# A change to a kernel

A Trainium2 kernel in raw Bass. Each change is traced through the code before it is run; then its result is given, and at the end why.

## The inputs

From the reference program:

~~~python
D_MODEL = 1024
BATCH = 1
SEQ = 1024
DEPTH = 2
DEC_BATCH = 8
DEC_SEQ = 8
PAST_LEN = 4096
PAGE_SIZE = 128
F32 = jnp.float32
EPS = 1e-6
N_EVEN = (DEPTH + 1) // 2
N_ODD = DEPTH // 2
GLA_HEADS = 4
GLA_DK = 64
GLA_DV = 128
GLA_RANK = 16
GLA_TAU = 16.0
GLA_CHUNK = 64
GLA_QK = GLA_HEADS * GLA_DK
GLA_VW = GLA_HEADS * GLA_DV
MLA_HEADS = 8
MLA_NOPE = 64
MLA_ROPE = 32
MLA_V = 64
MLA_QK = MLA_NOPE + MLA_ROPE
MLA_VW = MLA_HEADS * MLA_V
Q_LORA = 384
KV_LORA = 256
ROPE_THETA = 10000.0
Q_BLOCK = 128
EVEN_SPLITS = (GLA_QK, GLA_QK, GLA_VW, GLA_VW, GLA_RANK, Q_LORA, KV_LORA, MLA_ROPE, MLA_VW)
EVEN_IN = sum(EVEN_SPLITS)
EVEN_MIX = GLA_VW + MLA_VW
D_RNN = 1280
RNN_BLOCKS = 10
RNN_BW = D_RNN // RNN_BLOCKS
CONV_W = 4
LRU_C = 8.0
kernel_name = 'hybrid_gla_mla_rglru_step'
~~~

The reference program's inputs, by name, type and shape:

~~~text
x_prompt: float32 [1, 1024, 1024]
x_sample: float32 [8, 8, 1024]
state_gla: float32 [1, 8, 4, 64, 128]
cache_ckv: float32 [1, 320, 128, 256]
cache_kr: float32 [1, 320, 128, 32]
state_rglru_h: float32 [1, 8, 1280]
state_rglru_conv: float32 [1, 8, 3, 1280]
page_table: int32 [8, 32]
ln_even: float32 [1, 1024]
w_in_even: float32 [1, 1024, 2736]
gla_w_f2: float32 [1, 16, 256]
gla_b_f: float32 [1, 256]
gla_out_norm: float32 [1, 128]
mla_q_norm: float32 [1, 384]
mla_kv_norm: float32 [1, 256]
mla_w_uq: float32 [1, 384, 768]
mla_w_ukv: float32 [1, 256, 1024]
mla_qh_norm: float32 [1, 96]
mla_kh_norm: float32 [1, 96]
w_out_even: float32 [1, 1024, 1024]
ln_odd: float32 [1, 1024]
w_in_odd: float32 [1, 1024, 2560]
conv_w: float32 [1, 4, 1280]
conv_b: float32 [1, 1280]
rg_w_a: float32 [1, 10, 128, 128]
rg_b_a: float32 [1, 1280]
rg_w_x: float32 [1, 10, 128, 128]
rg_b_x: float32 [1, 1280]
rg_lambda: float32 [1, 1280]
w_out_odd: float32 [1, 1280, 1024]
~~~

## The kernel

This version passes the check below. Parts that the changes do not touch are left out, as marked.

~~~python
from contextlib import ExitStack
import itertools
import numpy as np
import concourse.bass as bass
from concourse import mybir
F32 = mybir.dt.float32
F32R = mybir.dt.float32r
I32 = mybir.dt.int32
ALU = mybir.AluOpType
ACT = mybir.ActivationFunctionType
X = mybir.AxisListType.X
EPS = 1e-6
P = 128
DM = 1024
KC = DM // P
SEQ = 1024
NB, NT = 8, 8
NS = NB * NT
TOK = SEQ + NS
PT = SEQ // P
TILES = PT + 1
HG, DK, DV, RANK = 4, 64, 128, 16
# ... lines 23 to 25 left out
HM, NOPE, ROPE, VD = 8, 64, 32, 64
QKD = NOPE + ROPE
QL, KVL = 384, 256
# ... lines 29 to 36 left out
PAST, PAGE = 4096, 128
NPG = PAST // PAGE
GP = 4
# ... lines 40 to 43 left out
HQ = HM * NT
# ... lines 45 to 52 left out
def over(ap, axis, n):
    a = ap.unsqueeze(axis)
    shape = list(a.shape)
    shape[axis] = n
    return a.broadcast_to(shape)
class Steps:
    def __init__(self, sem):
        self.sem, self.n = sem, 0
# ... lines 61 to 66 left out
        self.nc, self.ctx, self.kept = nc, ctx, {}
# ... lines 68 to 73 left out
    def sem(self, name):
        handle = self.nc.alloc_semaphore(name=name, num=self.spare.pop(0) if self.spare else None)
        self.own.append(handle)
        return handle
# ... lines 78 to 93 left out
        for first, last in runs:
            self.nc.gpsimd.sem_clear(range(first, last))
    def sb(self, ctx, name, shape, dt=F32, side="left"):
        return ctx.enter_context(self.nc.sbuf_tensor(name, shape, dt, side=side))
    def ps(self, ctx, name, shape):
        return ctx.enter_context(self.nc.psum_tensor(name, shape, F32))
def constants_in_sbuf(c, d, even):
    nc = c.nc
    loaded, c.mhalf_made, c.first_in = c.sem("constants_loaded"), c.sem("mhalf_made"), c.sem("first_constants")
    todo, soon = [], []
    def table(ctx, name, shape, rows_of=False, at=todo):
# ... lines 105 to 108 left out
    c.ident = table(c.ctx, "ident", [P, P], at=soon)
    c.ln_odd = table(c.ctx, "ln_odd", [P, KC])
    c.ones = c.sb(c.ctx, "ones", [P, P])
# ... lines 112 to 131 left out
        step = c.dve_steps
# ... lines 133 to 137 left out
def split_high(act, high, whole):
    return act.activation(high, whole, ACT.Copy)
def split_low(dve, low, whole, high):
    return dve.tensor_tensor(low, whole, high.bitcast(F32), ALU.subtract)
def norm_project_even(c, d, src, constants_of, xh, xl, gla_in, qm, km, et):
# ... lines 143 to 146 left out
    RAW, PARTS, NX = 5, 9, 3
    Q, V, GA, FACQ, CK, GB = range(6)
    blocks = {V: (C_V, VW), Q: (C_Q, 512), FACQ: (C_FA, RANK + QL), GA: (C_GA, VW), CK: (C_CK, KVROW), GB: (C_GB, VW)}
    turn = list(blocks)
    with ExitStack() as ctx:
        raw = c.sb(ctx, "w_even", [P, RAW, 512])
        wh = c.sb(ctx, "w_even_high", [P, PARTS, 512], F32R)
        wl = c.sb(ctx, "w_even_low", [P, PARTS, 512], F32R)
# ... lines 155 to 172 left out
        x_in = [c.sem(f"norm_x_in{i}") for i in range(NX)]
        squares, roots, normed, turned, gained, x_high, x_low = (
            c.sem("norm_" + n) for n in ("squares", "roots", "normed", "turned", "gained", "high", "low"))
        v_in = [c.sem(f"v_weights_in{i}") for i in range(2)]
        w_in = [c.sem(f"even_w_in{i}") for i in range(RAW)]
        w_high, w_low, w_used = c.sem("even_w_high"), c.sem("even_w_low"), c.sem("even_w_used")
# ... lines 179 to 183 left out
        decay_in, floored, soft, summed = (c.sem("decay_" + n) for n in ("in", "floored", "soft", "summed"))
        mid_made, end_made, exped, scaled = (c.sem("decay_" + n) for n in ("mid", "end", "exped", "scaled"))
# ... lines 186 to 190 left out
        before = {u: n for n, (u, _, _) in enumerate(spilled)}
# ... lines 192 to 202 left out
        with nc.Block() as block:
            @block.sync
            def _(sp):
                def x(t):
                    if t >= NX:
                        sp.wait_ge(normed, t - NX + 1)
                    sp.dma_start(xs[t % NX][0:rows(t), :], src(t)).then_inc(x_in[t % NX], 16)
# ... lines 210 to 384 left out
            def _(act):
# ... lines 386 to 393 left out
                def norm(t):
# ... lines 395 to 397 left out
                    act.activation(xn[t % 2][0:rows(t), :], xs[t % NX][0:rows(t), :], ACT.Copy,
                                   scale=ri[0:rows(t), t:t + 1]).then_inc(normed, 1)
# ... lines 400 to 455 left out
                for u, (b, i) in enumerate(units):
# ... lines 457 to 468 left out
                    elif b == Q:
                        act.wait_ge(made, u + 1)
                        dst = qk[:, i, :]
                        scale = DK ** -0.5 if i < 2 else 1.0
# ... lines 473 to 517 left out
def gla(c, d, big, ga, v, qk, qm, km, et, cqk, lat):
    first_sem = len(c.own)
    nc = c.nc
    with ExitStack() as ctx:
# ... lines 522 to 527 left out
        S = c.sb(ctx, "S", [P, 4, 2, DV])
# ... lines 529 to 535 left out
        pa, pk = [z[:, 0:2, :] for z in pak], pak[0][:, 2:4, :].rearrange("p a n -> p (a n)")
# ... lines 537 to 557 left out
        with nc.Block() as block:
# ... lines 559 to 575 left out
            def _(pe):
# ... lines 577 to 599 left out
                def turn(t):
# ... lines 601 to 607 left out
                for t in range(PT):
                    scores(t + 1)
                    po = out_of(t)
# ... lines 611 to 632 left out
                po = out_of(PT)
# ... lines 634 to 680 left out
            def _(act):
                for t in range(TILES):
                    r = rows(t)
                    act.wait_ge(tile_in[t // 3], 96)
                    for i, (a, b) in enumerate(((0, QL), (QL, QL + KVL), (QL + KVL, QL + KVROW))):
                        n = (QL, KVL, QKD)[i]
                        c.act_steps(act, act.activation(csq[0:r, 0:b - a], cqk[0:r, t, a:b], ACT.Square,
                                                        scale=n ** -0.5, accum_out=lat[0:r, t, i:i + 1]))
# ... lines 689 to 693 left out
                    act.activation(sq[0:r, :].rearrange("p (a n) -> p a n", a=2),
                                   pos[0:r, t % 2, :, 0:2 * DV], ACT.Square,
                                   scale=DV ** -0.5).then_inc(o_squared, 1)
# ... lines 697 to 779 left out
def rotate(dve, step, out, x, a, b, rot, each=False):
# ... lines 781 to 787 left out
def mla_heads(c, d, cqk, lat, QT, QS, KT, VB):
    first_sem = len(c.own)
    nc = c.nc
    with ExitStack() as ctx:
# ... lines 792 to 818 left out
        with nc.Block() as block:
# ... lines 820 to 924 left out
            def _(dve):
# ... lines 926 to 941 left out
                for t in range(TILES):
                    r = rows(t)
                    qt, kt = q[0:r, t % 2], k[0:r, t % 2]
                    rq, rk = rqk[0:r, t % 2, 0, :], rqk[0:r, t % 2, 1, :]
# ... lines 946 to 970 left out
def prompt_attention(c, d, big, QT, KT, VB, gbT, wk, nmask):
# ... lines 972 to 977 left out
    parts, order = [[] for _ in units], []
# ... lines 979 to 998 left out
    with ExitStack() as ctx:
# ... lines 1000 to 1004 left out
        rden = c.sb(ctx, "att_rden", [P, PT * HM])
# ... lines 1006 to 1009 left out
        po = [c.ps(ctx, f"att_po{i}", [P, 4, P]) for i in range(2)]
        causal_in, gates_in = c.sem("att_causal_in"), c.sem("att_gates_in")
        scored, maxed, exped, inverted, spread = (c.sem("att_" + n) for n in ("scored", "maxed", "exped", "inverted", "spread"))
        turned, kept_act, kept_dve = c.sem("p_turned"), c.sem("p_kept_act"), c.sem("p_kept_dve")
        valued, weighed = c.sem("valued"), c.sem("weighed")
# ... lines 1015 to 1027 left out
        with nc.Block() as block:
# ... lines 1029 to 1035 left out
            def _(pe):
# ... lines 1037 to 1046 left out
                def turn(n):
# ... lines 1048 to 1116 left out
            def _(dve):
                step = c.dve_steps
                dve.wait_ge(causal_in, 16)
                def biggest(n):
# ... lines 1121 to 1164 left out
def page_queries(c, d, QS, wk, nmask, WQ, qhl, QR, M, ACC, table, rotp, cp, kr, pages_in):
    first_sem = len(c.own)
    nc = c.nc
    with ExitStack() as ctx:
# ... lines 1169 to 1175 left out
        p4 = c.ps(ctx, "pq_4", [P, 16, P])
# ... lines 1177 to 1186 left out
        with nc.Block() as block:
# ... lines 1188 to 1245 left out
            def _(act):
# ... lines 1247 to 1251 left out
                act.activation(krT[:, :], pc[0:ROPE, 2, :], ACT.Copy).then_inc(act_done, 1)
# ... lines 1253 to 1258 left out
            def _(dve):
                step = c.dve_steps
                dve.tensor_copy(rep[:, :, :, :], over(c.qs_tok[:, :, NOPE:], 2, GP)).then_inc(dve_done, 1)
# ... lines 1262 to 1276 left out
                dve.sem_inc(parts_made, 1)
# ... lines 1278 to 1283 left out
                dve.sem_inc(dve_done, 1)
# ... lines 1285 to 1288 left out
                dve.sem_inc(queries_split, 1)
# ... lines 1290 to 1297 left out
                step(dve, dve.tensor_reduce(M[:, 1:], pm[0:HQ, :].rearrange("p (b n) -> p b n", b=NB), X, ALU.max))
                dve.tensor_tensor(diag[:, :, :], over(c.ident[0:HQ, 0:HQ], 1, NB), over(M[:, 1:], 2, HQ), ALU.mult)\
                   .then_inc(dve_done, 1)
                dve.wait_ge(pe_done, 7)
                dve.tensor_tensor(sn[:, :, :].rearrange("p b n -> p (b n)"), sn[:, :, :].rearrange("p b n -> p (b n)"),
                                  psn[0:NS, :], ALU.subtract).then_inc(dve_done, 1)
                for b in range(NB):
                    dve.wait_ge(pe_done, 8 + b)
                    dve.tensor_copy(ACC[:, b + 1, :], bank(b)).then_inc(dve_done, 1)
# ... lines 1307 to 1313 stand in the diff
    NG = NB * U
    NPAGES = NG * GP
    R, KR, KQ, CS = CACHED, KEYS, 3, 3
    IN = 2 * GP * 16
    MAGIC = 0x5F3759DF
    WIDE = HM // 2 * NOPE
    Q4 = NPG // 4
    AT = {"key": 0, "guess": 1, "root": (2, 3, 5), "scale": (6, 7, 8, 9), "biggest": (10, 11, 12, 13), "turn": 15,
# ... lines 1322 to 1327 stand in the diff
        ka = c.sb(ctx, "ka", [P, GP, ROPE])
        kb = c.sb(ctx, "kb", [P, GP, ROPE])
        krr = c.sb(ctx, "krr_p", [P, 2, GP * ROPE])
        krT = c.sb(ctx, "krT", [P, 2, P])
        ch = c.sb(ctx, "latents_high", [P, CS, 2, P], F32R)
        cl = c.sb(ctx, "latents_low", [P, CS, 2, P], F32R)
        sq = c.sb(ctx, "sq_p", [P, 2, HM, NOPE])
        ksq = c.sb(ctx, "ksq", [P, KQ, GP, ROPE])
        ssr = c.sb(ctx, "ssr", [P, 2, NPG])
        ss = c.sb(ctx, "ss", [P, 2, NPG, HM])
        rk = c.sb(ctx, "rk_p", [P, 2, NPG, HM])
        ra = c.sb(ctx, "ra", [P, NPG, HM])
        s1 = c.sb(ctx, "s1", [P, 2, NPG, HQ])
        mg = c.sb(ctx, "mg", [P, NPG // 4, HQ])
        mt = c.sb(ctx, "mt", [HQ, 2])
        corr = c.sb(ctx, "corr", [HQ, 2])
        dg = c.sb(ctx, "dg", [HQ, HQ])
# ... lines 1345 to 1347 left out
        pk = [c.ps(ctx, f"pg_k{i}", [P, 2, 512]) for i in range(2)]
        prs = c.ps(ctx, "pg_r", [P, 512])
        po = c.ps(ctx, "pg_o", [P, 512])
        (rotated, kr_turned, krT_kept, roped, rope_added, turned, high_kept, low_kept, expanded, squared, scores_kept,
         summed, keys_summed, queries_in, mg_made, max_turned, diag_made, spread, corr_in, corr_made,
         shifted, exped, valued, values_kept, folded, added, prepared) = (
            c.sem("pg_" + n) for n in (
                "rotated", "kr_turned", "krT_kept", "roped", "rope_added", "turned", "high_kept", "low_kept",
                "expanded", "squared", "scores_kept", "summed", "keys_summed", "queries_in",
                "mg_made", "max_turned", "diag_made", "spread", "corr_in", "corr_made", "shifted", "exped", "valued",
                "values_kept", "folded", "added", "prepared"))
# ... lines 1359 to 1364 stand in the diff
            @block.sync
            def _(sp):
                for g in range(AHEAD, NG):
                    if g >= R:
# ... lines 1369 to 1374 stand in the diff
                step = c.pool_steps
                def queries(b):
                    if b >= 2:
                        pool.wait_ge(expanded, NPG * (b - 1))
                    pool.tensor_copy(WQ[:, b % 2].rearrange("p k s a n -> p (k s a) n")[:, :, WIDE:],
                                     qhl[:, b].rearrange("p k s (a n) -> p (k s a) n", a=2)).then_inc(queries_in, 1)
                def keys(g):
                    pool.wait_ge(pages_in[g % KR], IN * (g // KR + 1))
                    if g >= KQ:
                        pool.wait_ge(keys_summed, g - KQ + 1)
# ... lines 1385 to 1394 left out
                    pool.sem_inc(rotated, 1)
# ... lines 1396 to 1404 left out
            def _(pe):
                def turn_keys(g):
                    pe.wait_ge(rotated, g + 1)
                    if g >= 2:
                        pe.wait_ge(rope_added, g - 1)
                    pe.transpose(turned_keys, krr[:, g % 2, :], c.ident[:, :]).then_inc(kr_turned, 1)
                def turn(p):
                    g, j = p // GP, p % GP
                    if j == 0:
                        pe.wait_ge(pages_in[g % KR], IN * (g // KR + 1))
# ... lines 1415 to 1419 left out
                def rope(g):
                    pe.wait_ge(krT_kept, min(g + 2, NG))
                    if g >= 1:
                        pe.wait_ge(rope_added, g)
                    pe.matmul(prs[:, 0:GP * HQ], krT[:, g % 2, :], QR[:, g // U, :, :].rearrange("p g n -> p (g n)"),
                              start=True, stop=True).then_inc(roped, 1)
                def expand(p):
# ... lines 1427 to 1430 left out
                    if p >= 2:
                        pe.wait_ge(scores_kept, p - 1)
                    for a in range(2):
                        for m, (w, s) in enumerate(((ch, 0), (ch, 1), (cl, 0))):
                            for k in range(2):
                                mm = pe.matmul(pk[p % 2][:, a, 0:WIDE + HQ // 2], w[:, p % CS, k, :], WQ[:, b % 2, k, s, a, :],
                                               start=(m == 0 and k == 0), stop=(m == 2 and k == 1))
                    mm.then_inc(expanded, 1)
                def values(b, s):
# ... lines 1440 to 1446 stand in the diff
                                       start=(s == 0 and j < 2), stop=(s == U - 1 and j >= 2))
                    mm.then_inc(valued, 1)
                def after(b, l):
                    if l == AT["turn"]:
                        pe.wait_ge(mg_made, b + 1)
                        if b >= 1:
                            pe.wait_ge(added, b)
# ... lines 1454 to 1460 stand in the diff
                    if l == AT["fold"]:
                        pe.wait_ge(values_kept, b + 1)
                        pe.matmul(po[0:HQ, 0:KVL + 1], fold[:, :], av[:, :], start=True, stop=True).then_inc(folded, 1)
                turn(0)
                turn(1)
                for p in range(NPAGES + LAST):
                    if p + 2 < NPAGES:
# ... lines 1468 to 1480 left out
            def _(act):
# ... lines 1482 to 1491 left out
                def squares(p):
                    b, l = p // NPG, p % NPG
                    act.wait_ge(expanded, p + 1)
                    if p >= 2:
                        act.wait_ge(summed, p - 1)
                    act.activation(sq[:, p % 2, :, :].rearrange("p (a h) w -> p a (h w)", a=2), pk[p % 2][:, :, 0:WIDE],
                                   ACT.Square, scale=QKD ** -0.5).then_inc(squared, 1)
                    if l == 0 and b >= 2:
                        act.wait_ge(valued, U * (b - 1))
                    act.activation(s1[:, b % 2, l, :].rearrange("p (a n) -> p a n", a=2), pk[p % 2][:, :, WIDE:WIDE + HQ // 2],
                                   ACT.Copy).then_inc(scores_kept, 1)
                def after(b, l):
# ... lines 1504 to 1506 left out
                    if l in AT["exp"]:
                        i = AT["exp"].index(l)
                        act.wait_ge(shifted, 4 * b + i + 1)
                        act.activation(quarter(s1[:, b % 2], i), quarter(s1[:, b % 2], i), ACT.Exp).then_inc(exped, 1)
                    if l == AT["keep"]:
                        act.wait_ge(valued, U * (b + 1))
                        if b >= 1:
                            act.wait_ge(folded, b)
                        act.activation(av[:, :], po[:, 0:KVL + 1], ACT.Copy).then_inc(values_kept, 1)
# ... lines 1516 to 1529 left out
            def _(dve):
# ... lines 1531 to 1534 left out
                dve.sem_inc(prepared, 1)
                def low(p):
                    dve.wait_ge(high_kept, p + 1)
                    dve.tensor_tensor(cl[:, p % CS, :, :], pc[p % 2][:, :, :], ch[:, p % CS, :, :].bitcast(F32),
                                      ALU.subtract).then_inc(low_kept, 1)
                def sums(p):
                    dve.wait_ge(squared, p + 1)
                    dve.tensor_reduce(ss[:, p // NPG % 2, p % NPG, :], sq[:, p % 2, :, :], X, ALU.add).then_inc(summed, 1)
                def add_rope(g):
                    b, s = g // U, g % U
                    dve.wait_ge(roped, g + 1)
                    dve.wait_ge(scores_kept, GP * (g + 1))
                    part = s1[:, b % 2, s * GP:(s + 1) * GP, :]
                    dve.tensor_tensor(part, part, prs[:, 0:GP * HQ].rearrange("p (g n) -> p g n", g=GP), ALU.add)\
                       .then_inc(rope_added, 1)
                def sum_keys(g):
                    b, s = g // U, g % U
# ... lines 1552 to 1559 stand in the diff
                        dve.wait_ge(summed, NPG * (b + 1))
                        step(dve, dve.tensor_scalar(r, r, 1 / QKD, EPS, ALU.mult, ALU.add))
                        step(dve, dve.tensor_tensor(x, x, over(r, 2, HM), ALU.add))
                    if l == AT["guess"]:
                        step(dve, dve.tensor_scalar(y.bitcast(I32), x.bitcast(I32), 1, None, ALU.logical_shift_right))
                        step(dve, dve.tensor_scalar(y.bitcast(I32), y.bitcast(I32), -1, MAGIC, ALU.mult, ALU.add))
                    if l in AT["root"]:
                        t = ra[:, :, :]
# ... lines 1568 to 1570 left out
                    if l in AT["scale"]:
                        i = AT["scale"].index(l)
                        dve.wait_ge(rope_added, U * (b + 1))
                        part = quarter(s, i).rearrange("p g (h q) -> p (g h) q", q=NT)
                        step(dve, dve.tensor_tensor(part, part,
                                                    over(quarter(y, i).rearrange("p g h -> p (g h)"), 2, NT), ALU.mult))
                    if l in AT["biggest"]:
                        i = AT["biggest"].index(l)
                        if i == 0 and b >= 1:
                            dve.wait_ge(max_turned, b)
# ... lines 1581 to 1583 left out
                        else:
# ... lines 1585 to 1588 left out
                            dve.sem_inc(mg_made, 1)
                    if l == AT["maximum"]:
                        m = M[:, b + 1:b + 2]
                        dve.wait_ge(max_turned, b + 1)
                        if b >= 1:
                            dve.wait_ge(corr_made, b)
                        step(dve, dve.tensor_reduce(mt[:, 0:1], po[0:HQ, 0:P], X, ALU.max))
                        step(dve, dve.tensor_tensor(mt[:, 0:1], mt[:, 0:1], m, ALU.max))
                        dve.tensor_tensor(mt[:, 1:2], m, mt[:, 0:1], ALU.subtract).then_inc(corr_in, 1)
                        dve.tensor_tensor(dg[:, :], c.ident[0:HQ, 0:HQ], mt[:, 0:1].broadcast_to([HQ, HQ]), ALU.mult)\
                           .then_inc(diag_made, 1)
# ... lines 1600 to 1606 stand in the diff
                        dve.scalar_tensor_tensor(out=ACC[:, b + 1, :], in0=ACC[:, b + 1, :], scalar=corr[:, b % 2:b % 2 + 1],
                                                 in1=po[0:HQ, 0:KVL + 1], op0=ALU.mult, op1=ALU.add).then_inc(added, 1)
                low(0)
                low(1)
                for p in range(NPAGES + LAST):
                    if p % GP == 0 and GP <= p <= NPAGES:
                        add_rope(p // GP - 1)
                    if p + 2 < NPAGES:
                        low(p + 2)
                    if p < NPAGES:
                        sums(p)
                    if p < NPAGES and p % GP == 3:
# ... lines 1619 to 1633 stand in the diff
        xl = c.sb(ctx, "out0_x_low", [P, 2, kc, P], F32R)
        xs = c.sb(ctx, "out0_res", [P, 2, DM])
        y = c.sb(ctx, "out0_y", [P, 2, DM])
        xn = c.sb(ctx, "norm1_xn", [P, DM])
        ms = c.sb(ctx, "norm1_ms", [P, TILES])
        ri = c.sb(ctx, "norm1_ri", [P, TILES])
        rden = c.sb(ctx, "rden", [HQ, NB])
        OT = c.sb(ctx, "OT", [P, 2, HM, NS])
        ob = c.sb(ctx, "ob_s", [NS, VW])
        gb = c.sb(ctx, "gb_s", [P, HM // 2, NS])
        py = [c.ps(ctx, f"out0_py{i}", [P, 2, 512]) for i in range(2)]
# ... lines 1645 to 1651 stand in the diff
        n_squared, n_rooted, normed, n_turned, gained = (
            c.sem("norm1_" + n) for n in ("squared", "rooted", "normed", "turned", "gained"))
        first_in, first_high, first_low = (c.sem("rg_first_" + n) for n in ("in", "high", "low"))
        gb_in, weighed, gated = c.sem("po_gb_in"), c.sem("po_weighed"), c.sem("po_gated")
        acc_turned, acc_kept, valued, ob_turned, sample_made = (
            c.sem("po_" + n) for n in ("acc_turned", "acc_kept", "valued", "ob_turned", "sample_made"))
# ... lines 1658 to 1668 stand in the diff
                sp.dma_start(wx[:, 0, :], d["rg_w_x"][0]).then_inc(first_in, 16)
                for t in range(TILES):
                    if t >= 2:
                        sp.wait_ge(summed, t - 1)
                    sp.dma_start(xs[0:rows(t), t % 2, :], residual(t)).then_inc(x_in[t % 2], 16)
                    if t >= 1:
                        sp.wait_ge(summed, t)
                        sp.dma_start(result(t - 1), y[0:rows(t - 1), (t - 1) % 2, :]).then_inc(stored[(t - 1) % 2], 16)
                sp.wait_ge(summed, TILES)
                sp.dma_start(result(PT), y[0:NS, PT % 2, :]).then_inc(stored[PT % 2], 16)
# ... lines 1679 to 1681 left out
            def _(pool):
                pool.wait_ge(first_in, 64)
                for z, w in enumerate((wu0, wg0)):
                    pool.tensor_copy(ws0[:, 2 * z], w[:, :, :]).then_inc(first_high, 1)
                    pool.wait_ge(first_high, z + 1)
                    split_low(pool, ws0[:, 2 * z + 1], w[:, :, :], ws0[:, 2 * z]).then_inc(first_low, 1)
# ... lines 1688 to 1693 left out
            def _(pe):
                def turn(t):
                    r = rows(t)
                    pe.wait_ge(normed, t + 1)
                    if t >= 1:
                        pe.wait_ge(gained, t)
                    else:
                        pe.wait_ge(acc_kept, 1)
                    for k in range(KC):
# ... lines 1703 to 1714 stand in the diff
                        for a in range(2):
                            mm = pe.matmul(py[t % 2][:, a, :], x[:, t % 2, k, :], v[:, k, a * 512:(a + 1) * 512],
# ... lines 1717 to 1731 stand in the diff
                        mm = pe.matmul(pv[0:NS, h * VD:(h + 1) * VD], OT[:, k, h, :],
                                       wk[:, k, h * P + NOPE:(h + 1) * P], start=(k == 0), stop=(k == 1))
                mm.then_inc(valued, 1)
                turned_in = {2: {4: 0}, 3: {0: 1, 5: 2}, **{t: {5: t - 1} for t in range(4, TILES)}}
                for t in range(2, TILES):
                    pe.wait_ge(summed, t - 1)
                    pe.wait_ge(x_low, t + 1)
                    for k in range(kc):
# ... lines 1740 to 1748 left out
                turn(PT)
            @block.scalar
            def _(act):
                def x(t):
                    if t >= 2:
                        act.wait_ge(made, t - 1)
                    if t == PT:
# ... lines 1756 to 1765 stand in the diff
                        x(t + 2)
                    act.wait_ge(summed, t + 1)
                    if t >= 1:
                        act.wait_ge(n_turned, t)
                    c.act_steps(act, act.activation(xn[0:r, :], y[0:r, t % 2, :], ACT.Square, scale=DM ** -0.5,
                                                    accum_out=ms[0:r, t:t + 1]))
                    act.sem_inc(n_squared, 1)
                    act.wait_ge(n_rooted, t + 1)
                    act.activation(xn[0:r, :], y[0:r, t % 2, :], ACT.Copy, scale=ri[0:r, t:t + 1]).then_inc(normed, 1)
            @block.vector
            def _(dve):
                step = c.dve_steps
                def x(t):
                    dve.wait_ge(x_high, t + 1)
                    if t >= 2:
# ... lines 1781 to 1794 stand in the diff
                                           p4[:, k, :].rearrange("p (b h q) -> p h b q", b=NB, h=HM))
                last.then_inc(acc_kept, 1)
                def gains(t):
                    r = rows(t)
                    dve.wait_ge(n_turned, t + 1)
                    dve.tensor_tensor(big[:, :, cols(t)], p4.rearrange("p a (k n) -> p (a k) n", n=P)[:, :, 0:r],
                                      over(gain[:, :], 2, r), ALU.mult).then_inc(gained, 1)
                for t in range(TILES):
# ... lines 1803 to 1808 left out
                    dve.wait_ge(x_in[t % 2], 16 * (t // 2 + 1))
# ... lines 1810 to 1814 left out
                    dve.tensor_tensor(y[0:r, t % 2, :], py[t % 2][0:r, :, :].rearrange("p a n -> p (a n)"),
                                      xs[0:r, t % 2, :], ALU.add).then_inc(summed, 1)
# ... lines 1817 to 1823 left out
                    if t == 2:
                        dve.wait_ge(ob_turned, 1)
                        dve.wait_ge(gb_in, 16)
                        dve.tensor_tensor(big[:, 4:8, SEQ:TOK], px[:, :, :], gb[:, :, :], ALU.mult).then_inc(sample_made, 1)
                gains(PT)
def rglru_and_out(c, d, xh, xl, x, yT, first, w8, w, residual, result):
    nc = c.nc
    HIST = CW - 1
    with ExitStack() as ctx:
# ... lines 1833 to 1859 left out
        w_in = [c.sem("rg_w_in0"), c.sem("rg_w_in1")]
# ... lines 1861 to 1863 left out
        w_high, w_low = c.sem("rg_w_high"), c.sem("rg_w_low")
        x_high, x_low = c.sem("rg_x_high"), c.sem("rg_x_low")
# ... lines 1866 to 1871 left out
        xo_high, xo_low, made_o, summed = (c.sem("proj_" + n) for n in ("x_high", "x_low", "made", "summed"))
# ... lines 1873 to 1877 left out
        RAW = (0, 1, 2, 3, 0, 4, 1, 2, 3, 0)
# ... lines 1879 to 1891 left out
        with nc.Block() as block:
# ... lines 1893 to 1968 left out
            def _(pe):
                with pe.Fori(0, RB // 2) as i:
                    for s in range(2):
                        n = 2 * i + s
                        for z, kept, made in ((0, u_kept, u_made), (1, g_kept, g_made)):
                            pe.wait_ge(w_low, 4 * i + (2 * s + z + 1))
                            pe.wait_ge(kept, n + 1)
                            wh, wl = ws[s][:, 2 * z], ws[s][:, 2 * z + 1]
# ... lines 1977 to 1991 left out
                def part(t, q):
# ... lines 1993 to 2030 left out
            def _(act):
# ... lines 2032 to 2041 left out
                def block_of(i, s, then=False):
# ... lines 2043 to 2061 left out
                    def root():
# ... lines 2063 to 2090 left out
            def _(dve):
# ... lines 2092 to 2197 left out
                for t in range(TILES):
# ... lines 2199 to 2207 left out
                    dve.tensor_tensor(y[t % 2][0:m, 0:DM], pz[t % 2][0:m, 0:2, :].rearrange("p a n -> p (a n)"),
                                      res[t % 2][0:m, 0:DM], ALU.add).then_inc(summed, 1)
# ... lines 2210 to 2212 left out
def program(nc, d):
    with ExitStack() as outer:
        c = Core(nc, outer)
        def x_in(t):
            return d["x_p"][cols(t), :] if t < PT else d["x_s"]
        def x_mid(t):
# ... lines 2219 to 2221 left out
        both = outer.enter_context(ExitStack())
        with ExitStack() as layer:
            constants_of = constants_in_sbuf(c, d, layer)
            with ExitStack() as even:
                lasting = even.enter_context(ExitStack())
                sample = even.enter_context(ExitStack())
                with ExitStack() as m:
                    lat = c.sb(m, "latent_roots", [P, TILES, 3])
                    with ExitStack() as g:
# ... lines 2231 to 2242 left out
                        big = c.sb(both, "big", [P, KC, TOK], F32, "right")
                        with ExitStack() as place:
                            w8 = c.sb(place, "out_w_parts", [P, 2, DM], F32R, "right")
                        wk = c.sb(both, "wk", [P, 2, HM * (NOPE + VD)], F32, "right")
# ... lines 2247 to 2254 left out
                        gla(c, d, big, ga, v, qk, qm, km, et, cqk, lat)
                    QT = c.sb(m, "QT", [QKD, HM, SEQ])
                    KT = c.sb(m, "KT", [QKD, HM, SEQ])
                    VB = c.sb(m, "VB", [P, PT, HM * VD])
                    mla_heads(c, d, cqk, lat, QT, QS, KT, VB)
# ... lines 2260 to 2282 stand in the diff
            rglru_and_out(c, d, xh, xl_odd, big, yT, first, w8, d["w_out_odd"], x_mid, y_out)
        both.close()
def constants():
    half = ROPE // 2
    inv = (10000.0 ** (-np.arange(half, dtype=np.float64) / half)).astype(np.float32)
# ... lines 2288 to 2362 left out
~~~

## The check

Each version is built for the chip and then run in the instruction-level simulator with its race detector on. The run must end, and the outputs must be finite and agree with the reference within bounds. A version can fail by a data race, a semaphore race, a deadlock, NaN or inf, wrong values, a read of memory that it has not written, or a refusal by the build. The simulator fills memory that was never written with NaN and refuses most reads of bytes that still belong to an earlier tile.

## Change 1, to the kernel above

~~~diff
--- before.py
+++ after.py
@@ -1307,7 +1307,7 @@
     c.retire(first_sem)
 def keys_of(wk):
     return wk[:, :, :].rearrange("p k (h w) -> p k h w", w=NOPE + VD)[:, :, :, 0:NOPE]
-def paged(c, d, WQ, qhl, QR, M, ACC, table, rotp, cp, kr, pages_in):
+def paged(c, d, WQ, qhl, QR, M, ACC, table, rotp, cp, kr, pages_in, w_first):
     first_sem = len(c.own)
     nc = c.nc
     U = NPG // GP
@@ -1322,6 +1322,10 @@
           "maximum": 16, "spread": 18, "shift": (19, 20, 21, 22), "exp": (20, 21, 22, 23), "values": (25, 29),
           "keep": 30, "fold": 33, "add": 34}
     LAST = 35
+    BY_QUARTERS = {14: (0, "open"), 15: (0, "root"), 16: (0, "root"), 17: (0, "root"), 18: (0, "scale"),
+                   23: (1, "open"), 24: (1, "root"), 25: (1, "root", "root"), 26: (1, "scale", "biggest"),
+                   27: (2, "open"), 28: (2, "root"), 29: (2, "root"), 30: (2, "root", "scale"), 31: (2, "biggest")}
+    AT_END = (3, "open", "root", "root", "root", "scale", "biggest")
     RUN = U // len(AT["values"])
     with ExitStack() as ctx:
         kg = c.sb(ctx, "kg", [P, GP, ROPE])
@@ -1359,6 +1363,8 @@
         turned_keys = prs[:, GP * HQ:GP * HQ + P]
         def quarter(t, i):
             return t[:, i * Q4:(i + 1) * Q4]
+        def spread_in(b):
+            return po[:, P:P + HQ] if b < NB - 1 else pk[0][:, 0, 0:HQ]
         def ended(p):
             return [(b, p - NPG * (b + 1)) for b in range(NB) if 0 <= p - NPG * (b + 1) < LAST]
         with nc.Block() as block:
@@ -1369,6 +1375,10 @@
                         sp.wait_ge(valued, g - R + 1)
                     sp.wait_ge(rotated, g - KR + 1)
                     load_group(sp, d, table, cp, kr, pages_in, g)
+                raw_first, first_in = w_first
+                sp.wait_ge(rotated, NG)
+                for k in range(2):
+                    sp.dma_start(raw_first[:, k, :], d["w_out_even"][k * P:(k + 1) * P, :]).then_inc(first_in[k], 16)
             @block.gpsimd
             def _(pool):
                 h = ROPE // 2
@@ -1440,7 +1450,10 @@
                     g = U * b + s
                     if s == 0:
                         pe.wait_ge(prepared, 1)
+                    if s == 0 and b < NB - 1:
                         pe.wait_ge(exped, 4 * b + 4)
+                    if s % 2 == 0 and b == NB - 1:
+                        pe.wait_ge(exped, 4 * b + s // 2 + 1)
                     for j in range(GP):
                         w = HALVES[j % 2]
                         mm = pe.matmul(po[w, 0:KVL + 1], s1[:, b % 2, s * GP + j, :], cp[:, g % R, j, :],
@@ -1454,7 +1467,9 @@
                         pe.transpose(po[0:HQ, 0:P], mg[:, 0, :], c.ident[:, :]).then_inc(max_turned, 1)
                     if l == AT["spread"]:
                         pe.wait_ge(diag_made, b + 1)
-                        pe.matmul(po[:, P:P + HQ], c.ones[0:HQ, :], dg[:, :], start=True, stop=True).then_inc(spread, 1)
+                        if b == NB - 1:
+                            pe.wait_ge(scores_kept, NPAGES)
+                        pe.matmul(spread_in(b), c.ones[0:HQ, :], dg[:, :], start=True, stop=True).then_inc(spread, 1)
                     if l in AT["values"]:
                         for s in range(RUN):
                             values(b, RUN * AT["values"].index(l) + s)
@@ -1552,8 +1567,42 @@
                     dve.wait_ge(rotated, g + 1)
                     dve.tensor_reduce(ssr[:, b % 2, s * GP:(s + 1) * GP], ksq[:, g % KQ, :, :], X, ALU.add)\
                        .then_inc(keys_summed, 1)
+                def last_batch(i, *parts):
+                    b = NB - 1
+                    x, y, t = (quarter(a, i) for a in (ss[:, b % 2], rk[:, b % 2], ra))
+                    s = s1[:, b % 2]
+                    if "open" in parts:
+                        r = ssr[:, b % 2, i * Q4:(i + 1) * Q4]
+                        dve.wait_ge(keys_summed, U * b + (i + 1) * U // 4)
+                        dve.wait_ge(summed, NPG * b + (i + 1) * Q4)
+                        step(dve, dve.tensor_scalar(r, r, 1 / QKD, EPS, ALU.mult, ALU.add))
+                        step(dve, dve.tensor_tensor(x, x, over(r, 2, HM), ALU.add))
+                        step(dve, dve.tensor_scalar(y.bitcast(I32), x.bitcast(I32), 1, None, ALU.logical_shift_right))
+                        step(dve, dve.tensor_scalar(y.bitcast(I32), y.bitcast(I32), -1, MAGIC, ALU.mult, ALU.add))
+                    for _ in range(parts.count("root")):
+                        step(dve, dve.tensor_tensor(t, y, y, ALU.mult))
+                        step(dve, dve.scalar_tensor_tensor(out=t, in0=t, scalar=-0.5, in1=x, op0=ALU.mult, op1=ALU.mult))
+                        step(dve, dve.scalar_tensor_tensor(out=y, in0=t, scalar=1.5, in1=y, op0=ALU.add, op1=ALU.mult))
+                    if "scale" in parts:
+                        dve.wait_ge(rope_added, U * b + (i + 1) * U // 4)
+                        part = quarter(s, i).rearrange("p g (h q) -> p (g h) q", q=NT)
+                        step(dve, dve.tensor_tensor(part, part, over(y.rearrange("p g h -> p (g h)"), 2, NT), ALU.mult))
+                    if "biggest" in parts:
+                        dve.wait_ge(max_turned, b)
+                        step(dve, dve.tensor_tensor(mg[:, :, :], quarter(s, 0) if i == 1 else mg[:, :, :],
+                                                    quarter(s, i), ALU.max))
+                        if i == 3:
+                            n = Q4 // 2
+                            while n:
+                                step(dve, dve.tensor_tensor(mg[:, 0:n, :], mg[:, 0:n, :], mg[:, n:2 * n, :], ALU.max))
+                                n //= 2
+                            dve.sem_inc(mg_made, 1)
                 def after(b, l):
                     x, y, s = ss[:, b % 2], rk[:, b % 2], s1[:, b % 2]
+                    if b == NB - 1 and l < AT["turn"]:
+                        if l == 0:
+                            last_batch(*AT_END)
+                        return
                     if l == AT["key"]:
                         r = ssr[:, b % 2, :]
                         dve.wait_ge(keys_summed, U * (b + 1))
@@ -1600,7 +1649,7 @@
                     if l in AT["shift"]:
                         dve.wait_ge(spread, b + 1)
                         part = quarter(s, AT["shift"].index(l))
-                        dve.tensor_tensor(part, part, over(po[:, P:P + HQ], 1, Q4), ALU.subtract).then_inc(shifted, 1)
+                        dve.tensor_tensor(part, part, over(spread_in(b), 1, Q4), ALU.subtract).then_inc(shifted, 1)
                     if l == AT["add"]:
                         dve.wait_ge(folded, b + 1)
                         dve.wait_ge(corr_made, b + 1)
@@ -1619,15 +1668,18 @@
                         sum_keys(p // GP)
                     for b, l in ended(p):
                         after(b, l)
+                    if p < NPAGES and p - NPG * (NB - 1) in BY_QUARTERS:
+                        last_batch(*BY_QUARTERS[p - NPG * (NB - 1)])
                 dve.wait_ge(added, NB)
     c.retire(first_sem)
-def finish_even(c, d, big, wk, ACC, w, residual, result, gain, first):
+def finish_even(c, d, big, wk, ACC, w, w_first, residual, result, gain, first):
     nc = c.nc
     kc, RAW = KC, 3
     wu0, wg0, ws0, wa, wx = first
     w_odd = d["w_in_odd"].rearrange("(k p) n -> p k n", p=P)
     with ExitStack() as ctx:
-        raw = c.sb(ctx, "out0_w", [P, RAW, DM])
+        raw_last = c.sb(ctx, "out0_w", [P, DM])
+        raw = w_first[0][:, 0, :], w_first[0][:, 1, :], raw_last[:, :]
         wh = c.sb(ctx, "out0_w_high", [P, kc, DM], F32R)
         wl = c.sb(ctx, "out0_w_low", [P, kc, DM], F32R)
         xh = c.sb(ctx, "out0_x_high", [P, 2, kc, P], F32R)
@@ -1645,7 +1697,7 @@
         p4 = c.ps(ctx, "po_4", [P, 2, 512])
         pv = c.ps(ctx, "po_v", [P, 512])
         px = c.ps(ctx, "po_x", [P, 4, NS])
-        w_in = [c.sem(f"out0_w_in{i}") for i in range(RAW)]
+        w_in = w_first[1] + [c.sem("out0_w_in2")]
         x_in, stored = ([c.shared(f"out_{n}{i}") for i in range(2)] for n in ("x_in", "stored"))
         w_high, w_low, x_high, x_low, made, summed = (
             c.shared("out_" + n) for n in ("w_high", "w_low", "x_high", "x_low", "made", "summed"))
@@ -1658,11 +1710,11 @@
         with nc.Block() as block:
             @block.sync
             def _(sp):
-                sp.dma_start(gb[:, :, :], d["gbT"][:, SEQ:TOK].rearrange("(j p) n -> p j n", p=P)).then_inc(gb_in, 16)
-                for k in range(kc):
+                for k in range(2, kc):
                     if k >= RAW:
                         sp.wait_ge(w_low, k - RAW + 1)
-                    sp.dma_start(raw[:, k % RAW, :], w[k * P:(k + 1) * P, :]).then_inc(w_in[k % RAW], 16)
+                    sp.dma_start(raw[k % RAW], w[k * P:(k + 1) * P, :]).then_inc(w_in[k % RAW], 16)
+                sp.dma_start(gb[:, :, :], d["gbT"][:, SEQ:TOK].rearrange("(j p) n -> p j n", p=P)).then_inc(gb_in, 16)
                 sp.dma_start(wu0[:, :, :], w_odd[:, :, 0:P]).then_inc(first_in, 16)
                 sp.dma_start(wg0[:, :, :], w_odd[:, :, DR:DR + P]).then_inc(first_in, 16)
                 sp.dma_start(wa[:, 0, :], d["rg_w_a"][0]).then_inc(first_in, 16)
@@ -1703,12 +1755,6 @@
                         mm = pe.transpose(p4[:, k // 4, k % 4 * P:k % 4 * P + r], xn[0:r, k * P:(k + 1) * P],
                                           c.ident[0:r, 0:r])
                     mm.then_inc(n_turned, 1)
-                pe.wait_ge(weighed, 1)
-                for k in range(2):
-                    for b in range(NB):
-                        mm = pe.transpose(p4[:, k, b * HQ:(b + 1) * HQ], ACC[:, b + 1, k * P:(k + 1) * P],
-                                          c.ident[0:HQ, 0:HQ])
-                mm.then_inc(acc_turned, 1)
                 def chunk(t, k):
                     products = ((xh, wh), (xh, wl), (xl, wh)) if t < PT else ((xh, wh), (xh, wl))
                     for part, (x, v) in enumerate(products):
@@ -1717,15 +1763,23 @@
                                            start=(k == 0 and part == 0),
                                            stop=(k == kc - 1 and part == len(products) - 1))
                     return mm
-                pe.wait_ge(x_low, 2)
                 for k in range(kc + 2):
                     for t, kt in ((0, k), (1, k - 2)):
                         if 0 <= kt < kc:
+                            if kt == 0:
+                                pe.wait_ge(x_low, t + 1)
                             if t == 0:
                                 pe.wait_ge(w_low, k + 1)
                             mm = chunk(t, kt)
                             if kt == kc - 1:
                                 mm.then_inc(made, 1)
+                    if k == 6:
+                        pe.wait_ge(weighed, 1)
+                        for kb in range(2):
+                            for b in range(NB):
+                                mm = pe.transpose(p4[:, kb, b * HQ:(b + 1) * HQ], ACC[:, b + 1, kb * P:(kb + 1) * P],
+                                                  c.ident[0:HQ, 0:HQ])
+                        mm.then_inc(acc_turned, 1)
                 pe.wait_ge(acc_kept, 1)
                 for h in range(HM):
                     for k in range(2):
@@ -1756,10 +1810,11 @@
                         act.wait_ge(sample_made, 1)
                     split_high(act, xh[:, t % 2, :, 0:rows(t)], big[:, :, cols(t)]).then_inc(x_high, 1)
                 x(0)
-                x(1)
                 for k in range(kc):
                     act.wait_ge(w_in[k % RAW], 16 * (k // RAW + 1))
-                    split_high(act, wh[:, k, :], raw[:, k % RAW, :]).then_inc(w_high, 1)
+                    split_high(act, wh[:, k, :], raw[k % RAW]).then_inc(w_high, 1)
+                    if k == 0:
+                        x(1)
                 for t in range(TILES):
                     r = rows(t)
                     if t + 2 < TILES:
@@ -1781,14 +1836,16 @@
                         dve.wait_ge(made, t - 1)
                     low = xl[:, t % 2, :, :] if t < PT else xh[:, t % 2, :, NS:]
                     split_low(dve, low, big[:, :, cols(t)], xh[:, t % 2, :, 0:rows(t)]).then_inc(x_low, 1)
-                step(dve, dve.reciprocal(rden[:, :], ACC[:, 1:, KVL]))
-                dve.tensor_tensor(ACC[:, 1:, 0:KVL], ACC[:, 1:, 0:KVL], over(rden[:, :], 2, KVL), ALU.mult)\
-                   .then_inc(weighed, 1)
                 x(0)
-                x(1)
                 for k in range(kc):
                     dve.wait_ge(w_high, k + 1)
-                    split_low(dve, wl[:, k, :], raw[:, k % RAW, :], wh[:, k, :]).then_inc(w_low, 1)
+                    split_low(dve, wl[:, k, :], raw[k % RAW], wh[:, k, :]).then_inc(w_low, 1)
+                    if k == 0:
+                        x(1)
+                    if k == 2:
+                        step(dve, dve.reciprocal(rden[:, :], ACC[:, 1:, KVL]))
+                        dve.tensor_tensor(ACC[:, 1:, 0:KVL], ACC[:, 1:, 0:KVL], over(rden[:, :], 2, KVL), ALU.mult)\
+                           .then_inc(weighed, 1)
                 dve.wait_ge(acc_turned, 1)
                 for k in range(2):
                     last = dve.tensor_copy(OT[:, k, :, :].rearrange("p h (b q) -> p h b q", b=NB),
@@ -2260,23 +2317,25 @@
                     gbT = c.sb(m, "gbT", [P, HM // 2, SEQ])
                     prompt_attention(c, d, big, QT, KT, VB, gbT, wk, nmask)
                 ACC = c.sb(even, "ACC", [HQ, NB + 1, KVL + 1])
+                raw_first = c.sb(even, "out0_w_first", [P, 2, DM])
+                w_first = raw_first, [c.sem(f"out0_w_in{i}") for i in range(2)]
                 with ExitStack() as pages:
                     WQ = c.sb(pages, "keys_queries", [P, 2, 2, 2, 2, HM // 2 * NOPE + HQ // 2], F32R)
                     qhl = c.sb(pages, "qabs_parts", [P, NB, 2, 2, HQ], F32R)
                     QR = c.sb(pages, "QR", [P, NB, GP, HQ])
                     M = c.sb(pages, "M", [HQ, NB + 1])
                     table = c.sb(pages, "table", [1, NB * NPG], I32)
-                    rotp = c.sb(pages, "rotp", [P, NPG, 2 * ROPE])
+                    rotp = raw_first[:, :, :].rearrange("p a (n r) -> p (a n) r", r=2 * ROPE)
                     cp = c.sb(pages, "cp", [P, CACHED, GP, KVL + 1])
                     kr = c.sb(pages, "kr", [P, KEYS, GP, ROPE])
                     pages_in = [c.sem(f"pages_in{s}") for s in range(KEYS)]
                     page_queries(c, d, QS, wk, nmask, WQ, qhl, QR, M, ACC, table, rotp, cp, kr, pages_in)
                     sample.close()
-                    paged(c, d, WQ, qhl, QR, M, ACC, table, rotp, cp, kr, pages_in)
+                    paged(c, d, WQ, qhl, QR, M, ACC, table, rotp, cp, kr, pages_in, w_first)
                 first = (c.sb(both, "wu0", [P, KC, P], F32, "right"), c.sb(both, "wg0", [P, KC, P], F32, "right"),
                          c.sb(both, "rg_w_parts0", [P, 4, KC, P], F32R, "right"),
                          c.sb(both, "wa", [P, 2, P], F32, "right"), c.sb(both, "wx", [P, 2, P], F32, "right"))
-                finish_even(c, d, big, wk, ACC, d["w_out_even"], x_in, x_mid, c.ln_odd, first)
+                finish_even(c, d, big, wk, ACC, d["w_out_even"], w_first, x_in, x_mid, c.ln_odd, first)
         yT = c.sb(outer, "yT", [P, RB, TOK])
         with ExitStack() as layer:
             xh = c.sb(layer, "x_odd_high", [P, KC, TOK], F32R)
~~~

### Trace

1. The hunks in diff order:
   - `paged` gains `w_first`.
   - The tables `BY_QUARTERS` and `AT_END` are added.
   - `spread_in(b)` gives `po[:, 128:192]` for b < 7 and `pk[0][:, 0, 0:64]` for b = 7.
   - The SP queue of `paged` appends two DMAs into `raw_first`, with semaphores `first_in[0..1]`.
   - `values` waits on `exped` by quarters for b = 7.
   - The spread matmul uses the new place, behind `scores_kept`.
   - DVE gains `last_batch` (`ss`, `rk`, `ra`, `ssr`, `s1`, `mg`), and `after` returns early for b = 7, l < 15.
   - The shift reads `spread_in(b)`.
   - `finish_even` builds `raw` from `raw_first` plus a 4 KiB `out0_w`, takes two semaphores from `w_first`, and loads from k = 2, with the `gb` load moved behind.
   - PE moves the ACC transposes to k = 6 and splits the `x_low` wait.
   - ACT and DVE move `x(1)` behind k = 0, and DVE moves the reciprocal behind k = 2.
   - `program` makes `rotp` a view of `raw_first`.

2. The view and the space. `raw_first` is [128, 2, 1024]. With r = 64, n is 16, so the view is [128, 32, 64], the old shape of `rotp`. It takes 8192 bytes per partition in both forms. In `finish_even` 12288 bytes become 4096 + 8192. The sum does not grow in either phase. `raw_first` belongs to `even`, so closing `pages` does not free it.

3. Can the weight DMA overwrite `rotp` while Pool reads it? SP runs `sp.wait_ge(rotated, NG)` with NG = 64, and Pool does `pool.sem_inc(rotated, 1)` once per `keys(g)`, so 64 comes after the last group. The operations in front of that increment are left out. The same count already releases `kr` slots to SP and `krr` to PE, so it is used as a completion signal. The unchanged printed paged code names `rotp` only as a parameter. `page_queries` ended in an earlier block.

4. Semaphores across the phases. `out0_w_in0/1` are made before `page_queries` and `paged` take `first_sem = len(c.own)`, so they lie below both retire ranges and keep their counts while a DMA is in flight. In `finish_even`, k = 0 and k = 1 wait 16 on their own semaphores. k = 2 uses `out0_w_in2`. k = 3 is issued after `w_low` ≥ 1 and brings semaphore 0 to 32 after slot 0 has been split by both engines; ACT waits 16*(3//3+1) = 32. k = 7 uses slot 1: counts 16, 32, 48 for k = 1, 4, 7, each behind the `w_low` of its predecessor. One DMA per semaphore is in flight, so the Trainium skill's warning (DMA page) about two DMAs sharing a count does not bite.

5. `last_batch`, self waits. For b = 7 the base page is 224, U = 8, Q4 = 8. Does any wait precede its own increment on DVE?
   - rel 14, quarter 0 open: `keys_summed` ≥ 58 and `summed` ≥ 232. `sum_keys` has run at pages 227, 231, 235 (59 groups) and `sums` to 238 (239 counts). Met.
   - rel 18 scale: `rope_added` ≥ 58; `add_rope` at page 240 has brought 60. Met.
   - rel 23: needs 60 and 240; g = 59 was summed at page 239. Met.
   - rel 26 scale: needs 60; page 248 has brought 62. Met.
   - rel 27: needs 62 and 248; g = 61 was summed at 247. Met.
   - rel 30: needs 62. Met.
   - Page 256: `add_rope(63)` stands in front of `after(7, 0)`, and `sum_keys(63)` was at 255, so 64, 256 and 64 are met.

6. Arithmetic. Each quarter has three roots: rel 15, 16, 17; rel 24 plus two at 25; rel 28, 29, 30; three in `AT_END`. The update t = y·y, t = −0.5·t·x, y = (t + 1.5)·y is the inverse-root step. The whole-batch path also has three roots, at 2, 3, 5. Every operation is wrapped in `step`. `ra`: batch 6 uses it at l = 2, 3, 5, which is rel 2 to 5, before rel 14, and quarters use disjoint ranges. `ss`, `rk`, `ssr` slot 1 is read by batch 5 only up to l = 9, long before. Later page sums write other columns.

7. `mg`. Batch 6 builds it at rel 10 to 13, and PE transposes it at l = 15. Quarter 1 waits `max_turned` ≥ 7, exactly batches 0 to 6. Could that wait deadlock? The transpose needs `mg_made` ≥ 7 (DVE rel 13) and `added` ≥ 6 (batch 5, l = 34, page 226, rel 2), both earlier on DVE. The maximum starts as max(q0, q1), with q0 scaled at rel 18, then takes q2 and q3. The halving runs n = 4, 2, 1 over 8 rows. `mg_made` reaches 8, as PE's `b + 1` asks. No quarter is missed and nothing is counted twice, since `after(7, l<15)` returns.

8. The spread in `pk[0]`. `pe.wait_ge(scores_kept, NPAGES)` = 256 puts ACT's last reads, page 254 from `pk[0]` and 255 from `pk[1]`, behind it. All `expand` calls have then completed, since ACT waited for `expanded`. The matmul has start and stop true and is [128, 64] in one bank, with no group open there. DVE waits `spread` ≥ 8. No later access by PE or ACT to that bank is printed in this block.

9. Early values. At b = 7, PE waits `exped` 29, 30, 31, 32 at s = 0, 2, 4, 6. s covers pages 4s to 4s+3, so s = 0, 1 are pages 0 to 7, quarter 0, and so on; ACT increments in that order. PE now writes `po` while DVE may still be shifting quarters 1 to 3. Would this be the PSUM bank collision of the Trainium skill's PSUM page? The shifts read `pk[0]`, a different tensor and bank. DVE's last `po` read before that, the maximum at l = 16, is in a `step` ahead of `diag_made`, which PE waited for. For b < 7 the spread is still in `po`, and `exped` ≥ 4b+4 still holds. The collision question closes by `spread_in`. Exponentials and value reads touch disjoint ranges of `s1`.

10. `finish_even` order. ACT: x(0), w0, x(1), w1, ... DVE: x(0), w0, x(1), w1, w2, reciprocal and product, w3 to w7, `acc_turned`. DVE's x(1) waits `x_high` 2, which ACT gives after w0 without needing DVE. PE's k = 0 needs `x_low` 1 and `w_low` 1; k = 2 reaches t = 1, kt = 0 and waits `x_low` 2. t = 1 always uses a weight two behind what `w_low` certified. `x_low` also carries the ACT writes of `xh`, because DVE waited for `x_high`.

11. The moved transposes. At k = 6 PE waits `weighed` 1, given after DVE k = 2, and DVE then finishes w3 to w7 without PE. PE needs `w_low` 8 at k = 7 and DVE waits for `acc_turned`, signalled at k = 6, so there is no cycle. The transposes write `p4` while the groups in `py` are open in other banks, so their bits are not cleared. `kb` avoids shadowing `k`, and `made` is attached to the chunk result before `mm` is replaced. It counts t = 0 at k = 7 and t = 1 at k = 9. SP's loads need `w_low` only up to 5; the later `gb` load is still awaited by `gb_in` at t = 2.

12. Weighing. No printed line gives a fault. The riskiest new accesses are the DMA over `rotp`, closed by `sp.wait_ge(rotated, NG)`, and early values beside the shifts, closed by `spread_in(b)` moving the spread to `pk[0]` behind `scores_kept` 256. The remainder of doubt lies in the left-out Pool lines and the semaphore supply while two handles live longer. The forecast is a pass.

Verdict before the run: it passes the check (chance of passing: 88 in 100).

### Result

The version passed the check. It also gave the right result on a Trainium2 chip.

## Why change 1 passed

A near version failed with a data race:

~~~text
PsumBankConflict: PSUM bank conflict (core 0): PE WRITE(pg_o) and the earlier DVE READ(pg_o) both use PSUM bank 7, partitions 0-31, and nothing orders them: the earlier instruction is DVE instruction #1611 and engine PE is only synchronized with DVE instructions through #1608.
Prior Instruction I-21671 : DVE TensorTensor wait:S[pg_spread]>=8 out=[dt.float32@s1_set+3584:[[4096, 128], [1, 512]]] in=[dt.float32@s1_set+3584:[[4096, 128], [1, 512]], dt.float32@pg_o_set+128:[[512, 128], [0, 8], [1, 64]]] op=AluOpType.subtract  update:S[pg_shifted]++1
[cut]
~~~

From that version to this one:

~~~diff
--- before.py
+++ after.py
@@ -1364,4 +1364,6 @@
         def quarter(t, i):
             return t[:, i * Q4:(i + 1) * Q4]
+        def spread_in(b):
+            return po[:, P:P + HQ] if b < NB - 1 else pk[0][:, 0, 0:HQ]
         def ended(p):
             return [(b, p - NPG * (b + 1)) for b in range(NB) if 0 <= p - NPG * (b + 1) < LAST]
@@ -1466,5 +1468,7 @@
                     if l == AT["spread"]:
                         pe.wait_ge(diag_made, b + 1)
-                        pe.matmul(po[:, P:P + HQ], c.ones[0:HQ, :], dg[:, :], start=True, stop=True).then_inc(spread, 1)
+                        if b == NB - 1:
+                            pe.wait_ge(scores_kept, NPAGES)
+                        pe.matmul(spread_in(b), c.ones[0:HQ, :], dg[:, :], start=True, stop=True).then_inc(spread, 1)
                     if l in AT["values"]:
                         for s in range(RUN):
@@ -1646,5 +1650,5 @@
                         dve.wait_ge(spread, b + 1)
                         part = quarter(s, AT["shift"].index(l))
-                        dve.tensor_tensor(part, part, over(po[:, P:P + HQ], 1, Q4), ALU.subtract).then_inc(shifted, 1)
+                        dve.tensor_tensor(part, part, over(spread_in(b), 1, Q4), ALU.subtract).then_inc(shifted, 1)
                     if l == AT["add"]:
                         dve.wait_ge(folded, b + 1)
~~~

The weakest place is the early value matmuls of the last batch. With `pe.wait_ge(exped, 4 * b + s // 2 + 1)`, PE at b = 7 starts on count 29, which implies only the first shift. Three shifts may still be running.

The near version kept the spread in `po[:, P:P + HQ]`. Its message names a DVE subtract waiting `pg_spread` >= 8 and reading `pg_o` at +128. The s1 offset 3584 is slot 1 (2048) plus 3 × 512, so this is quarter 3. PE was ordered only through #1608, and quarter 3 is #1611; #1608 is likely quarter 0. The PE write is not named by instruction; it is likely a first value matmul.

Here `spread_in(b)` sends batch 7 to `pk[0]`, so those shifts no longer read `pg_o`. `pe.wait_ge(scores_kept, NPAGES)` puts the spread write behind ACT's last reads of `pk`. For b < 7, and in the kernel before the change, `pe.wait_ge(exped, 4 * b + 4)` covered all four shifts through ACT's exponentials.

The deciding rule is in the message and on the PSUM page: two engines on one bank and quadrant need an order, even at disjoint columns. The value output spans columns 0 to 256 and thus overlaps the spread's columns as well.

The trace in hindsight. The forecast was right. Step 9 decided it: it asked whether PE writes `po` while DVE still shifts quarters 1 to 3, and closed it with `spread_in`. Step 8 supplied the other half, the reuse of `pk[0]` behind `scores_kept` 256. One sentence of step 10 is too strong: t = 1 does not always use a weight two behind what `w_low` certified. At k = 8 and k = 9 no new `w_low` wait runs, and kt = 6 and 7 are one and zero behind weight 7; both are covered by `w_low` 8, so its conclusion holds. Step 3 rested on left-out Pool lines in front of `pool.sem_inc(rotated, 1)`; the pass settles that doubt for the simulator, and the correct chip result agrees. Step 12's doubt over semaphore supply is settled too, since the version built and ran.

To carry over. When a wait for all quarters is split so that PE can start after the first, list every read or write by another engine in the output's PSUM bank and quadrants that the full wait had covered, disjoint columns included, and check that each is moved to another bank or quadrant or still ordered.
